# Transformer block with attention, mLSTM and Winograd-style gated feed-forward, final norm

A Trainium2 kernel in Tile, and a series of changes to it. Each change is traced through the code, then its result is given.

The kernel splits the fp32 operands of its projections into a high and a low part and forms each of those products from three matmuls that accumulate in PSUM. Attention and mLSTM heads come first, and work from a `queue` of generators is interleaved with the projections through `slot()`. The gate and up projections then run 22 blocks as seven-product Winograd multiplications: `left_factors` streams weight combinations through `raw`, `whi` and `wlo` tiles, `h2_sums` supplies the activation combinations, and `after` adds the products up. Activated blocks go to the DRAM tiles `actv` and `actd` by deferred `keep` calls; `variant` and `Gated` load them back for the down projection, which uses seven products for the first 16 blocks and plain ones for the rest. Tracked reads and writes of tiles, slot counts per tag and semaphores placed from them order the engines and the DMAs.

## The inputs

The reference program's inputs, by name, type and shape:

~~~text
x: float32 [1, 512, 2048]
norm1_g: float32 [1, 2048]
w_in: float32 [1, 2048, 6152]
conv_w: float32 [1, 4, 1024]
conv_b: float32 [1, 1024]
b_igate: float32 [1, 4]
b_fgate: float32 [1, 4]
mnorm_g: float32 [1, 4, 256]
lambda_q1: float32 [1, 64]
lambda_k1: float32 [1, 64]
lambda_q2: float32 [1, 64]
lambda_k2: float32 [1, 64]
subln_g: float32 [1, 128]
w_out: float32 [1, 2048, 2048]
norm2_g: float32 [1, 2048]
w_gate: float32 [1, 2048, 5632]
w_up: float32 [1, 2048, 5632]
w_down: float32 [1, 5632, 2048]
final_g: float32 [2048]
~~~

## The kernel

This version passes the check below. Parts that the changes do not touch are left out, as marked.

~~~python
import math
from contextlib import ExitStack
from functools import partial
from itertools import chain
import concourse.bass as bass
import concourse.tile as tile
from concourse import mybir
F32 = mybir.dt.float32
F32R = mybir.dt.float32r
AF = mybir.ActivationFunctionType
ALU = mybir.AluOpType
AX = mybir.AxisListType
S = 512
D = 2048
KT = D // 128
NFB = 5632 // 256
NWARM = 9
NSP = 4
CHUNKS = [4, 2]
EPS = 1e-6
CAP = 15.0
LAM_INIT = 0.8 - 0.6 * math.exp(0.0)
PACK = [("g2", 16), ("mg", 8), ("sg", 1), ("cw", 32), ("cb", 8), ("bg", 8),
        ("lam", 256), ("ident", 128), ("tri", 128), ("ones", 128)]
PACK_N = sum(n for _, n in PACK)
def build(nc, tc, ctx, a, out):
    def pool(name, bufs, **kw):
        return ctx.enter_context(tc.tile_pool(name=name, bufs=bufs, **kw))
# ... lines 29 to 32 left out
    PS = bass.MemoryType.PSUM
    def banks_of(*pools):
        st = ExitStack()
        return st, [st.enter_context(tc.tile_pool(name=n, bufs=b, space=PS, reuse_waits="tile")) for n, b in pools]
    psum = list(banks_of(("acc", 4), ("aux", 4)))
    dram = pool("dr", 1, space=bass.MemoryType.DRAM)
    def stage(*pools):
        st = ExitStack()
        return st, [st.enter_context(tc.tile_pool(name=n, bufs=b, reuse_waits="tile")) for n, b in pools]
    early, (pT, pS) = stage(("pt", 10), ("ps", 35))
    uid = [0]
    def nm(p):
        uid[0] += 1
        return f"{p}_{uid[0]}"
    def tA():
        return pa.tile([128, 512], F32R, tag="A", name=nm("A"))
    def tS(dt=F32):
        return pS.tile([128, 516], dt, tag="S", name=nm("S"))
    def tT(dt=F32):
        return pT.tile([128, 512], dt, tag="T", name=nm("T"))
    def tacc():
        return psum[1][0].tile([128, 512], F32, tag="acc", name=nm("acc"))
    def taux():
        return psum[1][1].tile([128, 512], F32, tag="aux", name=nm("aux"))
    def tc_(n, p=128, name="c"):
        return cp.tile([p, n], F32, tag=nm("t" + name), name=nm(name))
    def tsm(n, p=128, tag="sm"):
        return pc.tile([p, n], F32, tag=tag, name=nm(tag), bufs=1 if n > 64 else 6 if n == 1 else 2)
    junk = tc_(512, name="junk")
    V, SC, G, PE = nc.vector, nc.scalar, nc.gpsimd, nc.tensor
# ... lines 63 to 74 left out
    def split(hi, lo, src, scale=None):
        if scale is None:
            SC.copy(hi, src)
            V.tensor_tensor(lo, src, hi.bitcast(F32), ALU.subtract)
        else:
            SC.activation(hi, src, AF.Copy, scale=scale)
            V.scalar_tensor_tensor(lo, src, scale, hi.bitcast(F32), ALU.mult, ALU.subtract)
    seq, issued, used, limit = [], [], [0], [0]
    LA = 2
    def issue():
        src, n = seq[len(issued)]
        raw = pW.tile([128, 1024], F32, tag="raw", name=nm("raw"), bufs=7)
        hi = pW.tile([128, 1024], F32R, tag="whi", name=nm("whi"))
        lo = pW.tile([128, 1024], F32R, tag="wlo", name=nm("wlo"))
# ... lines 89 to 97 left out
    def granule():
        i = used[0]
        used[0] += 1
        while len(issued) <= min(i + LA, limit[0] - 1):
            issue()
        g = issued[i]
        issued[i] = None
        return g
    queue = []
    def fill(gen, steps, slots):
        queue.append([gen, steps / slots, 0.0])
    now = [0]
    def slot():
        now[0] += 1
        if queue:
            f = queue[0]
            f[2] += f[1]
            while f[2] >= 1.0 - 1e-9:
                f[2] -= 1.0
                if next(f[0], StopIteration) is StopIteration:
                    queue.pop(0)
                    break
    def drain():
        while queue:
            for _ in queue[0][0]:
                pass
            queue.pop(0)
    def three(acc, lh, ll, rh, rl, first, last):
        PE.matmul(acc, lh, rh, start=first, stop=False)
        PE.matmul(acc, lh, rl, start=False, stop=False)
        PE.matmul(acc, ll, rh, start=False, stop=last)
    def proj_tok(ng, n, xh, xl, evac, at=None):
        accs = [tacc() for _ in range(4)]
        for g in range(ng):
# ... lines 132 to 134 left out
            for tt in range(4):
# ... lines 136 to 143 left out
                slot()
    def proj_feat(xh, xl, banks, done):
        for g in range(4):
            wh, wl = granule()
            for f in range(2):
                for j in range(4):
# ... lines 150 to 152 left out
                    PE.matmul(banks[f], wh[:, cs], xh[k], start=first, stop=False)
                    PE.matmul(banks[f], wh[:, cs], xl[k], start=False, stop=False)
                    PE.matmul(banks[f], wl[:, cs], xh[k], start=False, stop=last)
                    if j % 2 == 1:
                        if last:
                            done(f)
                        slot()
    def rsqrt(dst, var, n):
# ... lines 161 to 165 left out
        if n == 1:
            V.scalar_tensor_tensor(t, r0, r0, var, ALU.mult, ALU.mult)
        else:
            V.tensor_tensor(t, r0, r0, ALU.mult)
            V.tensor_tensor(t, t, var, ALU.mult)
        V.tensor_scalar(t, t, -0.5, 1.5, ALU.mult, ALU.add)
        V.tensor_tensor(dst, r0, t, ALU.mult)
    def row_broadcast(dst, col):
        ps = taux()
        for tt in range(4):
            b = tsm(128, tag="rb")
            V.tensor_scalar(b, ones, col[:, tt:tt + 1], None, ALU.mult)
            PE.matmul(ps[:, tt * 128:tt * 128 + 128], b, ident, start=True, stop=True)
        SC.copy(dst, ps)
    xh, xl, xrs = [None] * KT, [None] * KT, [None] * KT
    ssum = tS()[:, :512]
    def load_x(kts):
        for kt in kts:
            xr = tS()[:, :512]
            nc.sync.dma_start(xr, a["xT"][kt])
            xh[kt], xl[kt] = tA(), tA()
            split(xh[kt], xl[kt], xr, scale=g1[:, kt:kt + 1])
            xrs[kt] = xr
    def squares(kts):
        for kt in kts:
            if kt == 0:
                SC.activation(ssum, xrs[kt], AF.Square)
            else:
                sq = tT()
                SC.activation(sq, xrs[kt], AF.Square)
                V.tensor_tensor(ssum, ssum, sq, ALU.add)
    neglam = tc_(1, name="neglam")
    sg8 = tc_(1, name="sg8")
    def scalars():
        lm = tsm(128, tag="lm")
        V.tensor_tensor(lm[:, 0:64], c["lam"][:, 0:64], c["lam"][:, 64:128], ALU.mult)
        V.tensor_tensor(lm[:, 64:128], c["lam"][:, 128:192], c["lam"][:, 192:256], ALU.mult)
        ls = tsm(2, tag="ls")
        V.tensor_reduce(ls, lm.rearrange("p (a d) -> p a d", a=2), AX.X, ALU.add)
        le = tsm(2, tag="le")
        SC.activation(le, ls, AF.Exp)
        V.tensor_tensor(neglam, le[:, 1:2], le[:, 0:1], ALU.subtract)
        V.tensor_scalar(neglam, neglam, -LAM_INIT, None, ALU.add)
        V.tensor_scalar(sg8, c["sg"], 1.0 - LAM_INIT, None, ALU.mult)
# ... lines 210 to 213 left out
    def stats1():
        ps = taux()
        for tt in range(4):
            PE.matmul(ps[:, tt:tt + 1], ssum[:, tt * 128:tt * 128 + 128], ones[:, 0:1], start=True, stop=True)
        var = tsm(4, tag="var")
        V.tensor_scalar(var, ps[:, 0:4], 1.0 / D, EPS, ALU.mult, ALU.add)
        rsqrt(rstd, var, 4)
        V.tensor_scalar(hrstd, rstd, 0.5, None, ALU.mult)
        row_broadcast(bc1, rstd)
        for i in range(2):
            nc.sync.dma_start(rot[i], a["rot"][i])
            V.tensor_tensor(rot[i], rot[i], bc1, ALU.mult)
    def rope(acc):
        xs, r = tT(), tT()
        for b in range(4):
            o = b ^ 1
            SC.copy(xs[b * 32:b * 32 + 32, :], acc[o * 32:o * 32 + 32, :])
        V.tensor_tensor(r, acc, rot[0], ALU.mult)
        V.tensor_tensor(xs, xs, rot[1], ALU.mult)
        V.tensor_tensor(r, r, xs, ALU.add)
        return r
    C = (slice(0, 64), slice(64, 128))
    def queries(acc):
        r = rope(acc)
        res = []
        for i in range(2):
            t = tS(F32R)[:, :512]
            SC.copy(t[C[i], :], r[C[i], :])
            V.tensor_tensor(t[C[1 - i], :], r[C[i], :], t[C[i], :].bitcast(F32), ALU.subtract)
            res.append(t)
        return res
    def keys(acc):
        r = rope(acc)
        his, los = [], []
        for i in range(2):
            t, l = tS(F32R)[:, :512], tS(F32R)[:, :512]
            SC.copy(t[C[i], :], r[C[i], :])
            G.tensor_copy(t[C[1 - i], :], t[C[i], :])
            V.tensor_tensor(l[C[i], :], r[C[i], :], t[C[i], :].bitcast(F32), ALU.subtract)
            G.tensor_copy(l[C[1 - i], :], l[C[i], :])
            his.append(t)
            los.append(l)
        return his + los
    def av_proj(at=None):
        res = []
        def evac(tt, acc):
            t = tS()
            SC.activation(t[:, :512], acc, AF.Copy, scale=rstd[:, tt:tt + 1])
            res.append(t)
        proj_tok(8, 512, xh, xl, evac, at)
        return res
# ... lines 265 to 267 left out
    def attention():
# ... lines 269 to 271 left out
        def scores(i):
            h, qt = divmod(i, 4)
            q, k = heads[h][1]
            w = qt * 128 + 128
# ... lines 276 to 298 left out
        def turn(i):
            qt = i % 4
            w = qt * 128 + 128
            e = E.pop(i)[0]
            pt = taux()
            for k in range(qt + 1):
                PE.transpose(pt[:, k * 128:k * 128 + 128], e[:, k * 128:k * 128 + 128], ident)
            aT[i] = tT()
            SC.copy(aT[i][:, :w], pt[:, :w])
        def values(i):
            h, qt = divmod(i, 4)
            w = qt * 128 + 128
            if qt == 0:
                po[h] = taux()
            t = aT.pop(i)
            hs = slice(h % 4 * 128, h % 4 * 128 + 128)
            for k in range(qt + 1):
# ... lines 316 to 318 left out
            if qt == 3:
                ot = tS()
                SC.copy(ot[:, :512], po.pop(h))
                ots.append(ot)
        def factors(g):
            cs = slice(g * 16, g * 16 + 16)
            var = tsm(16, tag="var16")
            V.tensor_tensor(var, ss[:, cs], r0[:, cs], ALU.mult)
            V.tensor_tensor(var, var, r0[:, cs], ALU.mult)
            V.tensor_scalar(var, var, 1.0 / 128, EPS, ALU.mult, ALU.add)
            sc = tsm(16, tag="sc16")
            rsqrt(sc, var, 16)
            V.tensor_tensor(r0[:, cs], sc, r0[:, cs], ALU.mult)
        def normed(h):
            on = tT()
            V.tensor_tensor(on.rearrange("p (a d) -> p a d", a=4), ots[h][:, :512].rearrange("p (a d) -> p a d", a=4),
                            r0[:, h * 4:h * 4 + 4].unsqueeze(2).broadcast_to([128, 4, 128]), ALU.mult)
            ots[h] = None
            return on
        def out(on):
            ps = taux()
            for qt in range(4):
                qs = slice(qt * 128, qt * 128 + 128)
                PE.transpose(ps[:, qs], on[:, qs], ident)
            hf = tS()
            SC.activation(hf[:, :512], ps, AF.Copy, scale=sg8)
            haf.append(hf)
        on = {}
        for i in range(41):
# ... lines 348 to 350 left out
            for g in range(2):
                h = i - g * 16 - 21
                if 0 <= h < 4:
                    out(on.pop(g * 4 + h))
                if 0 <= h + 1 < 4:
                    on[g * 4 + h + 1] = normed(g * 4 + h + 1)
# ... lines 357 to 371 left out
    limit[0] = len(seq)
    b0 = 4 * NSP
    for nb in CHUNKS[:-1]:
        seq += [(a["w_d"][b, n], 1024) for n in range(4) for b in range(b0, b0 + nb)]
        b0 += nb
    def start(g):
        if g == 0:
# ... lines 379 to 381 left out
            issue()
            nc.sync.dma_start(pk, a["pack"])
        if g < 6:
            load_x((2 * g + 4, 2 * g + 5))
        if g > 0:
            squares((2 * g - 2, 2 * g - 1) if g < 6 else range(10, 16) if g == 6 else ())
        if g == 3:
            scalars()
# ... lines 390 to 399 left out
    for h in range(8):
        banks = [tacc(), tacc()]
        qk = []
        proj_feat(xh, xl, banks, lambda f: qk.append((queries, keys)[f](banks[f])))
        heads.append((now[0], qk))
    mvh = [[None, None] for _ in range(4)]
    mvl = [[None, None] for _ in range(4)]
    gsb = tc_(32, name="gsb")
    def mv_tiles(tt, pr):
        if mvh[tt][pr] is None:
            for m, x in ((mvh, 1.0), (mvl, 0.0)):
                m[tt][pr] = tS(F32R)[:, :516].rearrange("p (a d) -> p a d", a=2)
                SC.activation(m[tt][pr][:, :, 256:258], ones[:, 0:4].rearrange("p (a d) -> p a d", a=2), AF.Copy, scale=x)
        return mvh[tt][pr], mvl[tt][pr]
# ... lines 414 to 430 left out
    def gates():
# ... lines 432 to 438 left out
        cr = tsm(16, tag="gc")
        V.scalar_tensor_tensor(cr, u1, -1.0, e, ALU.add, ALU.subtract)
        ru = tsm(16, tag="gr")
        V.reciprocal(ru, u1)
        V.tensor_tensor(cr, cr, ru, ALU.mult)
        lf = tsm(16, tag="glf")
        SC.activation(lf, u1, AF.Ln)
        V.tensor_tensor(lf, cr, lf, ALU.subtract)
        yield
        ps = taux()
        PE.matmul(ps[:, 0:16], tri, lf, start=True, stop=True)
        PE.matmul(ps[:, 16:32], ones, lf, start=True, stop=True)
        F = tc_(32, name="F")
# ... lines 452 to 454 left out
        V.scalar_tensor_tensor(u.rearrange("p (t g) -> p t g", g=4), thv[:, :, 0:4], CAP,
                               F[:, 0:16].rearrange("p (t g) -> p t g", g=4), ALU.mult, ALU.subtract)
        yield
        ps = taux()
# ... lines 459 to 461 left out
        M = tsm(128, p=16, tag="Mr")
        V.tensor_tensor_scan(M, ur, ur, -3.0e38, ALU.max, ALU.max)
        dg = tsm(16, p=16, tag="dg")
        V.tensor_scalar(dg, ident[0:16, 0:16], M[:, 127:128], None, ALU.mult)
        yield
        ps = taux()
        PE.matmul(ps[:, 0:16], ones[0:16, :], dg, start=True, stop=True)
        um = tsm(16, tag="um")
        V.tensor_copy(um, ps[:, 0:16])
        cc = tsm(16, tag="cc")
        V.memset(cc[:, 0:4], 0.0)
        for i in range(1, 4):
            p_, n_ = slice(4 * i - 4, 4 * i), slice(4 * i, 4 * i + 4)
            V.tensor_tensor(cc[:, n_], cc[:, p_], um[:, p_], ALU.max)
            V.tensor_tensor(cc[:, n_], cc[:, n_], tot[:, p_], ALU.add)
        V.tensor_tensor(dg, cc[0:16, :], ident[0:16, 0:16], ALU.mult)
        ccol = tsm(1, p=16, tag="ccol")
        V.tensor_reduce(ccol, dg, AX.X, ALU.add)
        V.tensor_scalar(M, M, ccol, None, ALU.max)
        md = dram.tile([16, 128], F32, name="md")
        nc.sync.dma_start(md, M)
        gt["md"] = md
        yield
# ... lines 485 to 492 left out
        for J in range(4):
            for I in range(J, 4):
                d = bias[:, (J * 4 + I) * 4:(J * 4 + I) * 4 + 4]
                if I == J:
                    V.tensor_copy(d, u[:, 4 * J:4 * J + 4])
                else:
                    q = (J * 4 + I - 1) * 4
                    V.tensor_tensor(d, bias[:, q:q + 4], tot[:, 4 * I - 4:4 * I], ALU.add)
# ... lines 501 to 523 left out
    def mlstm(h, q, k):
# ... lines 525 to 527 left out
        mbv = mb.rearrange("p (i t) -> p i t", i=4)
        nc.sync.dma_start(mbv, src)
        mmv = mm.rearrange("p (i t) -> p i t", i=4)
        G.affine_select(mmv, mbv, pattern=[[0, 4], [1, 128]], compare_op=ALU.is_ge, fill=1e30, base=0,
# ... lines 532 to 535 left out
        for p in range(2):
            P = {}
            for j2 in range(p + 1):
                s = taux()
                for J in (2 * j2, 2 * j2 + 1):
                    ks = slice(J * 128, J * 128 + 128)
                    qr = slice(p * 256, p * 256 + 256)
                    three(s[:, J % 2 * 256:J % 2 * 256 + 256], k[0][:, ks], k[1][:, ks], q[0][:, qr], q[1][:, qr],
                          True, True)
                d, hi, lo = tT(), tT(F32R), tT(F32R)
                for J in (2 * j2, 2 * j2 + 1):
                    for I in (2 * p, 2 * p + 1):
                        if I >= J:
                            b = (J * 4 + I) * 4 + h
                            o = J % 2 * 256 + I % 2 * 128
                            SC.activation(d[:, o:o + 128], (mmv if I == J else mbv)[:, I, :], AF.Exp,
                                          scale=-1.0, bias=gt["bias"][:, b:b + 1])
                            P[J, I] = hi[:, o:o + 128], lo[:, o:o + 128]
                for cs in (slice(0, 512),) if j2 < p else (slice(0, 256), slice(384, 512)):
                    V.scalar_tensor_tensor(d[:, cs], s[:, cs], qs, d[:, cs], ALU.mult, ALU.mult)
                    split(hi[:, cs], lo[:, cs], d[:, cs])
                yield
            yield
            for I in (2 * p, 2 * p + 1):
                ps = taux()
                for J in range(I + 1):
                    three(ps[:, 0:258], *P[J, I], mvh[J][h // 2][:, h % 2, :], mvl[J][h // 2][:, h % 2, :],
                          J == 0, J == I)
# ... lines 564 to 572 left out
    for h in range(4):
        banks = [tacc(), tacc()]
        qk = []
        proj_feat(xh, xl, banks, lambda f: qk.append(conv(banks[f], 2 * h + f)))
        drain()
        fill(mlstm(h, *qk), 15, 15.5 if h < 3 else 24)
    msc = tc_(16, name="msc")
    def mnorm():
        V.reciprocal(rr, rr)
        var = tsm(16, tag="var16")
        V.tensor_tensor(var, mss, rr, ALU.mult)
        V.tensor_tensor(var, var, rr, ALU.mult)
        V.tensor_scalar(var, var, 1.0 / 256, EPS, ALU.mult, ALU.add)
        rsqrt(msc, var, 16)
        V.tensor_tensor(msc, msc, rr, ALU.mult)
        V.tensor_scalar(msc, msc, 0.5, None, ALU.mult)
    hmT = []
    def mo_proj(ch):
        hm = []
        def evac(tt, acc):
            t = tS()
            SC.activation(t[:, :512], acc, AF.Tanh, scale=hrstd[:, tt:tt + 1])
            for hh in range(2):
                h = 2 * ch + hh
                cs = slice(hh * 256, hh * 256 + 256)
                V.tensor_scalar(t[:, cs], t[:, cs], 1.0, msc[:, tt * 4 + h:tt * 4 + h + 1], ALU.add, ALU.mult)
                V.tensor_tensor(t[:, cs], t[:, cs], num[h][tt // 2][:, (tt % 2) * 256:(tt % 2) * 256 + 256], ALU.mult)
            hm.append(t)
        def at(g):
            if ch == 0 and g == 6:
                drain()
                mnorm()
        proj_tok(8, 512, xh, xl, evac, at)
        return hm
    def hm_split(ch, hm):
        for j in range(4):
            ps = taux()
            for tt in range(4):
                PE.transpose(ps[:, tt * 128:tt * 128 + 128], hm[tt][:, j * 128:j * 128 + 128], ident)
            hi, lo = tA(), tA()
            split(hi, lo, ps, scale=c["mg"][:, ch * 4 + j:ch * 4 + j + 1])
            hmT.append((hi, lo))
            yield
    hm0 = mo_proj(0)
    def ha_split():
        for hf in haf:
            hi, lo = tA(), tA()
            split(hi, lo, hf[:, :512])
            haT.append((hi, lo))
            yield
# ... lines 623 to 626 left out
    x1d = dram.tile([4, 4, 128, 512], F32, name="x1d")
# ... lines 628 to 631 left out
        def __init__(self, i):
            self.i = i
        def __getitem__(self, k):
            return (haT + hmT)[k][self.i]
    def tX(dt=F32):
        return late[1].tile([128, 512], dt, tag="x", name=nm("x"), bufs=12)
    def tH(n):
        if n < 2:
            return late[2].tile([128, 512], F32R, tag="h", name=nm("h"), bufs=28)
        return tA()
    def h2_sums(n, xs, ms):
        v = xs.rearrange("p (m j t c) -> p m j t c", m=2, j=2, t=2)
        X = lambda j, t: v[:, ms, j - 1, t - 1, :]
        def put(name, src):
            if name not in h2[n]:
                h2[n][name] = tH(n), tH(n)
            hi, lo = (t.rearrange("p (m c) -> p m c", m=2)[:, ms] for t in h2[n][name])
            split(hi, lo, src)
        def tmp():
            return tX().rearrange("p (m c) -> p m c", m=2)[:, ms]
        put("X11", X(1, 1))
        T1, T2 = tmp(), tmp()
        V.tensor_tensor(T1, X(1, 2), X(1, 1), ALU.subtract)
        V.tensor_tensor(T2, X(2, 2), T1, ALU.subtract)
        put("T2", T2)
        yield
        V.tensor_tensor(X(1, 2), X(2, 2), X(1, 2), ALU.subtract)
        put("T3", X(1, 2))
        put("T1", T1)
        put("X21", X(2, 1))
        yield
        V.tensor_tensor(X(2, 1), X(2, 1), T2, ALU.subtract)
        put("T4", X(2, 1))
        put("X22", X(2, 2))
        yield
    def h2_turn(n, xs, x1, j):
        ps = taux()
        for tt in range(4):
            PE.transpose(ps[:, tt * 128:tt * 128 + 128], x1[tt][:, j * 128:j * 128 + 128], ident)
        SC.activation(xs[:, j * 512:j * 512 + 512], ps, AF.Copy, scale=c["g2"][:, n * 4 + j:n * 4 + j + 1])
    def tXS():
        return late[3].tile([128, 2048], F32, tag="xs", name=nm("xs"), bufs=1)
    def h2_split(n, x1):
        xs = tXS()
        for j in range(4):
            h2_turn(n, xs, x1, j)
            yield
        yield from h2_sums(n, xs, slice(0, 2))
    def open_late():
        drain()
        early.close()
        st, pools = stage(("lx", 1), ("lh", 1), ("ls", 1))
        late.extend([st] + pools)
    for n in range(4):
        x1 = []
        def load_x1():
            for tt in range(4):
                t = tX()
                x1.append(t)
                V.tensor_copy(t[:, 0:1], msc[:, 0:1])
                nc.sync.dma_start(t, a["x"][tt * 128:tt * 128 + 128, n * 512:n * 512 + 512])
        def at(g):
            if g == 4:
                if n == 0:
                    open_late()
                load_x1()
        def evac(tt, acc):
            t = x1[tt]
            V.tensor_tensor(t, acc, t, ALU.add)
            SC.activation(junk, t, AF.Square, accum_out=ss2[:, tt * 4 + n:tt * 4 + n + 1])
            G.dma_start(x1d[tt, n], t)
        proj_tok(8, 512, Rows(0), Rows(1), evac, at)
        drain()
        if n < 3:
            fill(h2_split(n, x1), 7, 16)
    def col_stats(dst, ss):
        var = tsm(4, tag="var")
        V.tensor_reduce(var, ss.rearrange("p (a b) -> p a b", a=4), AX.X, ALU.add)
        V.tensor_scalar(var, var, 1.0 / D, EPS, ALU.mult, ALU.add)
        rsqrt(dst, var, 4)
    rstd2 = tc_(4, name="rstd2")
    bc2 = bc1
    actd = dram.tile([2, NFB, 2, 128, 512], F32, name="actd")
    actv = dram.tile([2, 7, 2 * NSP, 128, 512], F32, name="actv")
    LAP = 2
    ORDER = ["P1", "P6", "P7", "P5", "P2", "P4", "P3"]
    RIGHT = {"P1": "X11", "P6": "T2", "P7": "T3", "P5": "T1", "P2": "X21", "P4": "T4", "P3": "X22"}
    def tW(tag, dt=F32, bufs=3):
        return pW.tile([128, 1024], dt, tag=tag, name=nm(tag), bufs=bufs)
    DOWN = ["P1", "P5", "P3", "P7", "P2", "P6", "P4"]
    more = []
    def tR():
        return more[1].tile([128, 1024], F32, tag="raw2", name=nm("raw2"), bufs=7)
    def left_factors():
        def loads(w, g):
            r = []
            for q in range(4):
                t = tW("raw", bufs=7)
                nc.sync.dma_start(t, a[w][g, q])
                r.append(t)
            return r
        def parts(src):
            hi, lo = tW("whi", F32R), tW("wlo", F32R)
            split(hi, lo, src)
            return hi, lo
        todo = [(w, g) for g in range(NFB) for w in ("w_g", "w_u")]
        nxt = loads(*todo[0])
        for i in range(len(todo)):
            w11, w12, w21, w22 = nxt
            yield parts(w11)
            s1 = tW("raw", bufs=7)
            V.tensor_tensor(s1, w21, w22, ALU.add)
            V.tensor_tensor(w21, w11, w21, ALU.subtract)
            V.tensor_tensor(w11, s1, w11, ALU.subtract)
            yield parts(w11)
            yield parts(w21)
            yield parts(s1)
            if i + 1 < len(todo):
                nxt = loads(*todo[i + 1])
            yield parts(w12)
            yield parts(w22)
            V.tensor_tensor(w12, w12, w11, ALU.subtract)
            yield parts(w12)
        def load(u, i, h):
            j, n = ((0, 0), (0, 1), (1, 1), (1, 0))[i]
            t = tR() if (h if u else i > 1) else tW("raw", bufs=7)
            nc.sync.dma_start(t, a["w_ds"][u // 2, u % 2, j, n, h])
            return t
        order = [(u, i, h) for u in range(2 * NSP) for i in range(4) for h in range(2)]
        got = {}
        pos = [0]
        def upto(k):
            while pos[0] < min(k, len(order)):
                got[order[pos[0]]] = load(*order[pos[0]])
                pos[0] += 1
        upto(4)
        for u in range(2 * NSP):
            for pi, name in enumerate(DOWN):
                if u or pi:
                    upto(8 * u + (8, 8, 8, 10, 10, 12, 14)[pi])
                for h in range(2):
                    B11, B12, B22, B21 = (got.get((u, i, h)) for i in range(4))
                    t, o = {"P1": (B11, None), "P5": (B11, B12), "P3": (B22, None), "P7": (B12, B22),
                            "P2": (B21, None), "P6": (B11, B22), "P4": (B21, B11)}[name]
                    if o is not None:
                        V.tensor_tensor(t, t, o, ALU.add)
                    yield parts(t)
    gen = left_factors()
    ahead = []
    def factor(lap=LAP):
        while len(ahead) <= lap:
            ahead.append(next(gen, None))
        return ahead.pop(0)
    def product(bank, w, name, ms=range(8)):
        for m in ms:
            cs = slice(m * 128, m * 128 + 128)
            xs = slice(m % 2 * 256, m % 2 * 256 + 256)
            hi, lo = (t[:, xs] for t in h2[m // 2][name])
            PE.matmul(bank, w[0][:, cs], hi, start=m == 0, stop=False)
            PE.matmul(bank, w[0][:, cs], lo, start=False, stop=False)
            PE.matmul(bank, w[1][:, cs], hi, start=False, stop=m == 7)
    def stats2():
        col_stats(rstd2, ss2)
        yield
        row_broadcast(bc2, rstd2)
        yield
    st2 = stats2()
    L, R = slice(0, 256), slice(256, 512)
    cur_v = {}
    more_a, nAA = [], [0]
    def tAA():
        nAA[0] += 1
        if (nAA[0] - 1) % 38 < 32:
            return tA()
        return more_a[0].tile([128, 512], F32R, tag="aa", name=nm("aa"))
    def variant(ci, name, into):
        v = ["P1", "P7", "P2", "P4", "P5", "P6", "P3"].index(name)
        into[name] = []
        for h in range(2):
            into[name].append((tAA(), tAA()))
            for p in range(2):
                nc.sync.dma_start(into[name][h][p].bitcast(F32), actv[p, v, 2 * ci + h])
    later = []
    def group(scale, done, first=False, last=False):
        banks = {}
        ps, u, C1, C2 = (tX() for _ in range(4))
        def bank(name):
            if name not in banks:
                banks[name] = (tacc, taux)[len(banks) % 2]()[:, L]
            return banks[name]
        def add(out_, name, other):
            V.tensor_tensor(out_, banks[name], other, ALU.add)
        def after(name):
            if later and name in ("P1", "P6", "P7", "P2"):
                later.pop(0)()
            if name == "P1":
                SC.copy(ps[:, L], banks[name])
            if name == "P6":
                add(u[:, L], name, ps[:, L])
            if name == "P7":
                add(u[:, R], name, u[:, L])
            if name == "P5":
                add(C2[:, R], name, u[:, R])
                add(ps[:, R], name, u[:, L])
            if name == "P2":
                add(C1[:, L], name, ps[:, L])
            if name == "P4":
                add(C2[:, L], name, u[:, R])
                done(1, C2)
            if name == "P3":
                add(C1[:, R], name, ps[:, R])
                done(0, C1)
        order = list(ORDER)
        if first:
            xs = tXS()
            ws = {}
            for i, name in enumerate(order[:3]):
                ws[name] = factor(0)
                product(bank(name), ws[name], name_of(name), range(6))
                if i < 2:
                    for j in (2 * i, 2 * i + 1):
                        h2_turn(3, xs, x1, j)
                    for _ in h2_sums(3, xs, slice(i, i + 1)):
                        pass
            for name in order[:3]:
                product(bank(name), ws[name], name_of(name), range(6, 8))
                after(name)
            order = order[3:]
            next(st2)
        for name in order:
            w = factor()
            product(bank(name), w, name_of(name))
            if first and name == "P2":
                next(st2)
            after(name)
            if last:
                i = {"P1": 0, "P6": 1, "P5": 2, "P4": 3}.get(name)
                if i is not None:
                    variant(0, DOWN[i], cur_v)
    def name_of(p):
        return RIGHT[p]
    for g in range(NFB):
        sl = [None, None]
        def gate(i, t):
            V.tensor_tensor(t, t, bc2, ALU.mult)
            SC.activation(t, t, AF.Silu)
            sl[i] = t
        def up(i, t):
            V.tensor_tensor(t, t, sl[i], ALU.mult)
            def halves(t):
                hi, lo = tX(F32R)[:, :t.shape[1]], t.bitcast(F32R)
                split(hi, lo, t)
                return hi, lo
            if g >= 4 * NSP:
                def keep(t, g=g, i=i):
                    for p, r in enumerate(halves(t)):
                        G.dma_start(actd[p, g, i], r.bitcast(F32))
                later.append(partial(keep, t))
                return
            sl[i] = t
            if i == 1:
                return
            C1, C2 = sl
            Sa, Sb = tX(), tX()
            V.tensor_tensor(Sa[:, L], C1[:, R], C2[:, R], ALU.subtract)
            V.tensor_tensor(Sa[:, R], Sa[:, L], C1[:, L], ALU.subtract)
            V.tensor_tensor(Sb[:, L], C2[:, L], Sa[:, R], ALU.add)
            V.tensor_tensor(C1[:, R], C1[:, L], C1[:, R], ALU.subtract)
            cs = slice(g % 2 * 256, g % 2 * 256 + 256)
            def keep(k, t, g=g, cs=cs):
                for p, r in enumerate(halves(t)):
                    r = r.bitcast(F32)
                    if k == 6:
                        G.dma_start(actv[p, 6, g // 2, :, cs], r)
                    else:
                        G.dma_start(actv[p, k:k + 2, g // 2, :, cs].rearrange("v p c -> p v c"),
                                    r.rearrange("p (v c) -> p v c", v=2))
            later.extend(partial(keep, k, t) for k, t in ((0, C1), (2, C2), (4, Sa), (6, Sb[:, L])))
        group(None, gate, first=g == 0)
        group(None, up, last=g == NFB - 1)
    for f in later:
        f()
    late[0].close()
# ... lines 915 to 918 left out
    class Gated:
        def __init__(self, b0, nb):
            self.b0, self.nb, self.got = b0, nb, []
        def more(self, new):
            if len(self.got) < 2 * self.nb:
                b = self.b0 + len(self.got) // 2
                for i in range(2):
                    self.got.append((new(), new()))
                    for p in range(2):
                        nc.sync.dma_start(self.got[-1][p].bitcast(F32), actd[p, b, i])
    M = [{}, {}]
    psum[0].close()
    pst, (pP1,) = banks_of(("p1", 2))
    psum[:] = banks_of(("pair", 2))
    chunks = [Gated(4 * NSP, CHUNKS[0]), Gated(4 * NSP + CHUNKS[0], CHUNKS[1])]
    NEXT = {(0, 3): 0, (0, 5): 1, (1, 1): 2, (1, 2): 3, (1, 3): 4, (1, 4): 5, (1, 5): 6}
    def product_down(banks, w, name, h, fresh_, done_):
        for m in range(2):
            rs = slice(m * 512, m * 512 + 512)
            hi, lo = got_v[name][h]
            for tt in range(2):
                ts = slice(m * 256 + tt * 128, m * 256 + tt * 128 + 128)
                three(banks[tt], hi[:, ts], lo[:, ts], w[0][:, rs], w[1][:, rs],
                      fresh_ and h == 0 and m == 0, done_ and h == 1 and m == 1)
    for u in range(2 * NSP):
        ci, dg = divmod(u, 2)
        if dg == 0:
            cur_v = [cur_v if ci == 0 else cur_v[1], {}]
        got_v = cur_v[0]
        for pi, name in enumerate(DOWN):
            if u == 0 and pi < 3:
                variant(0, DOWN[4 + pi], got_v)
            nxt = NEXT.get((dg, pi))
            if nxt is not None:
                if ci + 1 < NSP:
                    variant(ci + 1, DOWN[nxt], cur_v[1])
                elif nxt < CHUNKS[0]:
                    chunks[0].more(tAA)
            if name == "P1":
                if ci == 0:
                    M[dg][name] = pP1.tile([128, 1024], F32, tag="p1", name=nm("p1"))
                bank, fresh_, done_ = M[dg][name], ci == 0, ci == NSP - 1
            else:
                bank, fresh_, done_ = psum[1][0].tile([128, 1024], F32, tag="pair", name=nm("pair")), True, True
            banks = bank[:, 0:512], bank[:, 512:1024]
            for h in range(2):
                product_down(banks, factor(), name, h, fresh_, done_)
            if name == "P1":
                continue
            if ci == 0:
                M[dg][name] = pM.tile([128, 1024], F32, tag="M", name=nm("M"), bufs=12)
                SC.copy(M[dg][name], bank)
            else:
                V.tensor_tensor(M[dg][name], bank, M[dg][name], ALU.add)
    psum[0].close()
    psum[:] = banks_of(("acc", 4))
# ... lines 975 to 977 left out
    x1 = [[None] * 4 for _ in range(4)]
    def combine(dg):
        P1, P2, P3, P4, P5, P6, P7 = (M[dg][f"P{i}"] for i in range(1, 8))
        def out_(t, i, n):
            for tl in range(2):
                tt = 2 * i + tl
                x1[tt][2 * dg + n] = t[:, tl * 512:tl * 512 + 512]
                SC.activation(x1[tt][2 * dg + n], x1[tt][2 * dg + n], AF.Copy, scale=rstd2[:, tt:tt + 1])
                G.dma_start(x1[tt][2 * dg + n], x1d[tt, 2 * dg + n], accum_op=ALU.add)
        V.tensor_tensor(P2, P2, P1, ALU.add)
        out_(P2, 0, 0)
        V.tensor_tensor(P6, P6, P1, ALU.add)
        yield
        V.tensor_tensor(P7, P7, P6, ALU.add)
        V.tensor_tensor(P4, P4, P7, ALU.add)
        out_(P4, 1, 0)
        yield
        V.tensor_tensor(P3, P3, P5, ALU.add)
        V.tensor_tensor(P3, P3, P6, ALU.subtract)
        out_(P3, 0, 1)
        yield
        V.tensor_tensor(P5, P5, P7, ALU.subtract)
        out_(P5, 1, 1)
        yield
    def tB():
        return pB.tile([128, 512], F32R, tag="b", name=nm("b"), bufs=14)
    ssf = tc_(16, name="ssf")
    class Part:
        def __init__(self, g, i):
            self.g, self.i = g, i
        def __getitem__(self, k):
            return self.g.got[k][self.i]
    spare = iter([tAA] * 22 + [tB] * 14 + [tAA] * 4)
    def tL():
        return next(spare)()
    wL = [[], []], [[], []], [[], []], [[], []]
    def last_weights():
        for b in range(CHUNKS[-1]):
            for n in range(4):
                r = tW("raw", bufs=7)
                nc.sync.dma_start(r, a["w_d"][NFB - CHUNKS[-1] + b, n])
                yield
                for j in range(2):
                    hi, lo = tL(), tL()
                    split(hi, lo, r[:, j * 512:j * 512 + 512])
                    wL[n][0].append(hi)
                    wL[n][1].append(lo)
                yield
# ... lines 1026 to 1028 left out
    for n in range(4):
        def evac(tt, acc):
            t = x1[tt][n]
            V.scalar_tensor_tensor(t, acc, rstd2[:, tt:tt + 1], t, ALU.mult, ALU.add)
        def at(g):
            if g < 2:
                next(steps)
            if n > 0 and (n, g) != (3, 3):
                next(wait, None)
                if n > 1:
                    next(wait, None)
            if n == 3 and g >= nb - 2:
                chunks[1].more(tL)
        proj_tok(nb, 512, Part(q, 0), Part(q, 1), evac, at)
# ... lines 1043 to 1045 left out
    nk = 2 * CHUNKS[-1]
    while len(act.got) < nk:
        act.more(tL)
    act = act.got
    fg = []
    for i in range(2):
        t = tW("raw", bufs=7)
        nc.sync.dma_start(t, a["final_g"][:, i * 1024:i * 1024 + 1024].broadcast_to([128, 1024]))
        fg += [t[:, 0:512], t[:, 512:1024]]
    for tt in range(4):
# ... lines 1056 to 1071 left out
        for n in (0, 3, 1, 2):
            if n == 3:
                V.scalar_tensor_tensor(xt[n], xt[n], r, fg[n], ALU.mult, ALU.mult)
            elif n < 2:
                SC.activation(xt[n], xt[n], AF.Copy, scale=r)
            else:
                V.tensor_scalar(xt[n], xt[n], r, None, ALU.mult)
            nc.sync.dma_start(out[ts, n * 512:n * 512 + 512], xt[n])
    last.close()
    mst.close()
    psum[0].close()
    pst.close()
def _layout(np, inp):
# ... lines 1085 to 1087 left out
    def cols(v):
        return np.asarray(v).reshape(-1, 128).T
    def tok(w, n):
        k = w.shape[0]
        return w.reshape(k // 256, 2, 128, w.shape[1] // n, n).transpose(3, 0, 2, 1, 4).reshape(
            w.shape[1] // n, k // 256, 128, 2 * n)
    def blocks(w):
        return w.reshape(8, 2, 128, w.shape[1] // 256, 2, 128).transpose(3, 4, 1, 2, 0, 5).reshape(
            w.shape[1] // 256, 4, 128, 1024)
    def feat(w):
        return w.reshape(4, 4, 128, w.shape[1] // 256, 256).transpose(3, 0, 2, 1, 4).reshape(
            w.shape[1] // 256, 4, 128, 1024)
# ... lines 1100 to 1105 left out
    wd = inp["w_down"][0].reshape(NFB, 2, 128, 4, 512).transpose(0, 3, 2, 1, 4).reshape(NFB, 4, 128, 1024)
    wds = inp["w_down"][0][:NSP * 1024].reshape(NSP, 2, 2, 2, 128, 2, 2, 512).transpose(0, 5, 3, 6, 1, 4, 2, 7).reshape(
        NSP, 2, 2, 2, 2, 128, 1024)
    pos = np.arange(S, dtype=f32)
    inv = f32(10000.0) ** (-np.arange(32, dtype=f32) / f32(32))
    ang = pos[:, None] * inv[None, :]
    cos, sin = np.cos(ang).T.astype(f32), np.sin(ang).T.astype(f32)
    rot = np.stack([np.concatenate([cos] * 4), np.concatenate([-sin, sin, -sin, sin])])
    def row(v):
        return np.broadcast_to(np.asarray(v).reshape(1, -1), (128, np.asarray(v).size))
# ... lines 1116 to 1119 left out
    i = np.arange(128)
    parts = {
        "g2": cols(inp["norm2_g"][0]), "mg": cols(inp["mnorm_g"][0]),
        "sg": cols(inp["subln_g"][0]), "cw": cw, "cb": cb,
# ... lines 1124 to 1127 left out
    }
    pack = np.concatenate([parts[n] for n, _ in PACK], axis=1)
    arrays = {
        "x": x, "xT": x.T.reshape(KT, 128, S), "pack": pack, "rot": rot, "g1": cols(inp["norm1_g"][0]), "final_g": inp["final_g"].reshape(1, D),
        "w_b": tok(wb, 512), "w_mv": tok(np.concatenate([mi, mf, mvw], axis=1), 344), "w_mqk": feat(wmqk), "w_aqk": feat(waqk),
        "w_o": tok(wo, 512), "w_g": blocks(inp["w_gate"][0]), "w_u": blocks(inp["w_up"][0]), "w_d": wd, "w_ds": wds,
    }
    return {k: np.ascontiguousarray(v) for k, v in arrays.items()}
def program(arrays):
    from contextlib import ExitStack
    import concourse.bacc as bacc
    nc = bacc.Bacc("TRN2", target_bir_lowering=False, num_devices=1, dynamic_dma_scratch_size=2048)
    a = {k: nc.dram_tensor(f"in_{k}_dram", v.shape, mybir.dt.from_np(v.dtype), kind="ExternalInput").ap()
         for k, v in arrays.items()}
    out = nc.dram_tensor("out_0_dram", (S, D), F32, kind="ExternalOutput").ap()
    with tile.TileContext(nc) as tc, ExitStack() as ctx:
        build(nc, tc, ctx, a, out)
    return nc, {f"in_{k}_dram": v for k, v in arrays.items()}
def kernel(**inputs):
    import numpy as np
    from concourse.bass_utils import run_bass_kernel_spmd
    nc, feed = program(_layout(np, {k: np.asarray(v) for k, v in inputs.items()}))
    r = run_bass_kernel_spmd(nc, [feed], core_ids=[0])
    return r.results[0]["out_0_dram"].reshape(1, S, D)
~~~

## The check

Each version is built for the chip and then run in the instruction-level simulator with its race detector on. The run must end, and the outputs must be finite and agree with the reference within bounds. A version can fail by a data race (a PSUM bank conflict among them), a semaphore race, a deadlock, NaN or inf, wrong values, a read of memory that it has not written, or a refusal by the build. The simulator fills memory that was never written with NaN and refuses most reads of bytes that still belong to an earlier tile. Tile gives a tile its slot at its first write; tiles of one tag take their slots in the order in which the code first writes them, while other ready work may be reordered; a deadlock over slots is found when the kernel is built.

## Change 1, to the kernel above

~~~diff
--- before.py
+++ after.py
@@ -725,9 +725,11 @@
     def left_factors():
         def loads(w, g):
             r = []
-            for q in range(4):
+            for q, q2 in ((0, None), (2, 3), (0, 2), (1, None), (3, None)):
                 t = tW("raw", bufs=7)
                 nc.sync.dma_start(t, a[w][g, q])
+                if q2 is not None:
+                    G.dma_start(t, a[w][g, q2], accum_op=ALU.add)
                 r.append(t)
             return r
         def parts(src):
@@ -737,20 +739,17 @@
         todo = [(w, g) for g in range(NFB) for w in ("w_g", "w_u")]
         nxt = loads(*todo[0])
         for i in range(len(todo)):
-            w11, w12, w21, w22 = nxt
+            w11, s1, s3, w12, w22 = nxt
             yield parts(w11)
-            s1 = tW("raw", bufs=7)
-            V.tensor_tensor(s1, w21, w22, ALU.add)
-            V.tensor_tensor(w21, w11, w21, ALU.subtract)
-            V.tensor_tensor(w11, s1, w11, ALU.subtract)
+            V.tensor_tensor(w11, w11, s1, ALU.add)
             yield parts(w11)
-            yield parts(w21)
+            yield parts(s3)
             yield parts(s1)
             if i + 1 < len(todo):
                 nxt = loads(*todo[i + 1])
             yield parts(w12)
             yield parts(w22)
-            V.tensor_tensor(w12, w12, w11, ALU.subtract)
+            V.tensor_tensor(w12, w12, w11, ALU.add)
             yield parts(w12)
         def load(u, i, h):
             j, n = ((0, 0), (0, 1), (1, 1), (1, 0))[i]
@@ -821,9 +820,9 @@
             return banks[name]
         def add(out_, name, other):
             V.tensor_tensor(out_, banks[name], other, ALU.add)
+        def less(out_, name, other):
+            V.tensor_tensor(out_, banks[name], other, ALU.subtract)
         def after(name):
-            if later and name in ("P1", "P6", "P7", "P2"):
-                later.pop(0)()
             if name == "P1":
                 SC.copy(ps[:, L], banks[name])
             if name == "P6":
@@ -831,12 +830,12 @@
             if name == "P7":
                 add(u[:, R], name, u[:, L])
             if name == "P5":
-                add(C2[:, R], name, u[:, R])
-                add(ps[:, R], name, u[:, L])
+                less(C2[:, R], name, u[:, R])
+                V.tensor_tensor(ps[:, R], u[:, L], banks[name], ALU.subtract)
             if name == "P2":
                 add(C1[:, L], name, ps[:, L])
             if name == "P4":
-                add(C2[:, L], name, u[:, R])
+                less(C2[:, L], name, u[:, R])
                 done(1, C2)
             if name == "P3":
                 add(C1[:, R], name, ps[:, R])
~~~

The change builds the gate and up factors from five loads, two summed by accumulating DMAs, flips signs in the P5 and P4 steps of `after`, and drops the `later.pop(0)()` call there. Two things are to be checked: whether each product in `after`, P6 included, is combined with its factor's sign, and whether every deferred `keep` writes `actd` and `actv` before `variant` reads and frees its `x` slot in time.

Name the tiles `a[w][g, 0]` to `a[w][g, 3]` A11, A12, A21, A22. P6 now multiplies A11+A21+A22 by T2 and P7 multiplies A11+A21 by T3. P1−P6+P7 equals −(A21·X11+A22·T2), which the `less` steps of P5 and P4 undo. P6 still runs `add(u[:, L], name, ps[:, L])`, so `u[:, L]` holds P1+P6 and the quadrants built on it are wrong.

Each up group with `g < 4 * NSP` defers four `keep` calls on C1, C2, Sa and Sb of tag `x`. Only `for f in later:` after the loop calls them, behind even the first four `variant` calls, which read `actv`. The tag has 12 slots.

At P5 of the up group of g = 2, g = 0 and 1 hold 8, the gate pair 2, `ps` and `u` 2, so `less(C2[:, R], name, u[:, R])` gets none. The gate pair and `u` are last read beside this C2 and C1; `ps` with C1, behind C2 in the tag. Each `keep` first writes a new `hi`, also behind C2. Nothing frees a slot: the build deadlocks before any value exists.

Verdict: it deadlocks.

Result: the version deadlocked.

~~~text
DeadlockException: Deadlock detected!
Tile A_2767_17484 (needed by I-17486, InstDMACopy from kernel.py::812) is waiting for a slot of tag 'A' of pool 'pa' (bufs=32); all of that tag's slots are held by A_1359_7014, A_1360_7015, A_1363_7022, A_1364_7023, A_1368_7045, A_1369_7046, A_1370_7049, A_1371_7050, A_1372_7053, A_1373_7054, A_1374_7070, A_1375_7071, A_1376_7074, A_1377_7075, A_1405_7265, A_1406_7266, A_1409_7273, A_1410_7274, A_1411_7278, A_1412_7279, A_1413_7282, A_1414_7283, A_1415_7286, A_1416_7287, A_1417_7291, A_1418_7292, A_1419_7295, A_1420_7296, A_2760_17446, A_2761_17447, A_2762_17450, A_2763_17451.
[cut]
~~~

## Change 2, to the kernel above

~~~diff
--- before.py
+++ after.py
@@ -725,9 +725,11 @@
     def left_factors():
         def loads(w, g):
             r = []
-            for q in range(4):
+            for q, q2 in ((0, None), (2, 3), (0, 2), (1, None), (3, None)):
                 t = tW("raw", bufs=7)
                 nc.sync.dma_start(t, a[w][g, q])
+                if q2 is not None:
+                    G.dma_start(t, a[w][g, q2], accum_op=ALU.add)
                 r.append(t)
             return r
         def parts(src):
@@ -737,20 +739,17 @@
         todo = [(w, g) for g in range(NFB) for w in ("w_g", "w_u")]
         nxt = loads(*todo[0])
         for i in range(len(todo)):
-            w11, w12, w21, w22 = nxt
+            w11, s1, s3, w12, w22 = nxt
             yield parts(w11)
-            s1 = tW("raw", bufs=7)
-            V.tensor_tensor(s1, w21, w22, ALU.add)
-            V.tensor_tensor(w21, w11, w21, ALU.subtract)
-            V.tensor_tensor(w11, s1, w11, ALU.subtract)
+            V.tensor_tensor(w11, w11, s1, ALU.add)
             yield parts(w11)
-            yield parts(w21)
+            yield parts(s3)
             yield parts(s1)
             if i + 1 < len(todo):
                 nxt = loads(*todo[i + 1])
             yield parts(w12)
             yield parts(w22)
-            V.tensor_tensor(w12, w12, w11, ALU.subtract)
+            V.tensor_tensor(w12, w12, w11, ALU.add)
             yield parts(w12)
         def load(u, i, h):
             j, n = ((0, 0), (0, 1), (1, 1), (1, 0))[i]
@@ -821,18 +820,20 @@
             return banks[name]
         def add(out_, name, other):
             V.tensor_tensor(out_, banks[name], other, ALU.add)
+        def less(out_, name, other):
+            V.tensor_tensor(out_, banks[name], other, ALU.subtract)
         def after(name):
             if later and name in ("P1", "P6", "P7", "P2"):
                 later.pop(0)()
             if name == "P1":
                 SC.copy(ps[:, L], banks[name])
             if name == "P6":
-                add(u[:, L], name, ps[:, L])
+                V.tensor_tensor(u[:, L], ps[:, L], banks[name], ALU.subtract)
             if name == "P7":
                 add(u[:, R], name, u[:, L])
             if name == "P5":
-                add(C2[:, R], name, u[:, R])
-                add(ps[:, R], name, u[:, L])
+                less(C2[:, R], name, u[:, R])
+                V.tensor_tensor(ps[:, R], u[:, L], banks[name], ALU.subtract)
             if name == "P2":
                 add(C1[:, L], name, ps[:, L])
             if name == "P4":
~~~

The change forms two weight sums of `left_factors` with accumulating DMAs, replaces its subtractions by additions, and adjusts how `after` combines P6 and P5. Two things are to be checked: whether each accumulating `G.dma_start` runs after the `nc.sync` load of its `raw` tile and before that tile's readers, and whether the signs in `after` for P6, P5 and P4 match the factors `left_factors` now yields.

`loads` fills a `raw` tile by `nc.sync.dma_start` and, for s1 and s3, issues `G.dma_start` with `accum_op=ALU.add` on the same tile; `parts` and `V.tensor_tensor` read it later in the code. The Trainium skill, "DMA: Bandwidth & Descriptors", states that an accumulate must wait for the earlier DMA's semaphore. Both write one tile, so the tracked dependences place that wait and order the tile's readers behind both DMAs. This place holds.

Call the four weight tiles A11, A12, A21, A22. P1 is A11·X11, P6 is (A11+A21+A22)·T2, P7 is (A11+A21)·T3, with T2 = X22−X12+X11 and T3 = X22−X12. So `u[:, R]` = P1−P6+P7 = −(A21·X11+A22·T2). P5−`u[:, R]` gives A21·X12+A22·X22, as wanted.

P4 is A22·(X21−T2), so A21·X11+A22·X21 is P4−`u[:, R]`. The line under P4 stays `add(C2[:, L], name, u[:, R])`, which yields A22·X21−2·A22·T2−A21·X11. `done(1, C2)` hands this to `gate` and `up`, so the second feature half of every block is wrong for tokens 0 to 255.

Verdict: it gives wrong values.

Result: the version gave wrong values.

~~~text
output 0 (1, 512, 2048): relative error 9.263e-01 (under 2e-2 is asked for); farthest at (0, 10, 430): -51.711490631103516 for 90.38969421386719
~~~

## Change 3, to the kernel above

~~~diff
--- before.py
+++ after.py
@@ -725,9 +725,11 @@
     def left_factors():
         def loads(w, g):
             r = []
-            for q in range(4):
+            for q, q2 in ((0, None), (2, 3), (0, 2), (1, None), (3, None)):
                 t = tW("raw", bufs=7)
                 nc.sync.dma_start(t, a[w][g, q])
+                if q2 is not None:
+                    G.dma_start(t, a[w][g, q2], accum_op=ALU.add)
                 r.append(t)
             return r
         def parts(src):
@@ -737,20 +739,17 @@
         todo = [(w, g) for g in range(NFB) for w in ("w_g", "w_u")]
         nxt = loads(*todo[0])
         for i in range(len(todo)):
-            w11, w12, w21, w22 = nxt
+            w11, s1, s3, w12, w22 = nxt
             yield parts(w11)
-            s1 = tW("raw", bufs=7)
-            V.tensor_tensor(s1, w21, w22, ALU.add)
-            V.tensor_tensor(w21, w11, w21, ALU.subtract)
-            V.tensor_tensor(w11, s1, w11, ALU.subtract)
+            V.tensor_tensor(w11, w11, s1, ALU.add)
             yield parts(w11)
-            yield parts(w21)
+            yield parts(s3)
             yield parts(s1)
             if i + 1 < len(todo):
                 nxt = loads(*todo[i + 1])
             yield parts(w12)
             yield parts(w22)
-            V.tensor_tensor(w12, w12, w11, ALU.subtract)
+            V.tensor_tensor(w12, w12, w11, ALU.add)
             yield parts(w12)
         def load(u, i, h):
             j, n = ((0, 0), (0, 1), (1, 1), (1, 0))[i]
@@ -821,22 +820,24 @@
             return banks[name]
         def add(out_, name, other):
             V.tensor_tensor(out_, banks[name], other, ALU.add)
+        def less(out_, name, other):
+            V.tensor_tensor(out_, banks[name], other, ALU.subtract)
         def after(name):
             if later and name in ("P1", "P6", "P7", "P2"):
                 later.pop(0)()
             if name == "P1":
                 SC.copy(ps[:, L], banks[name])
             if name == "P6":
-                add(u[:, L], name, ps[:, L])
+                V.tensor_tensor(u[:, L], ps[:, L], banks[name], ALU.subtract)
             if name == "P7":
                 add(u[:, R], name, u[:, L])
             if name == "P5":
-                add(C2[:, R], name, u[:, R])
-                add(ps[:, R], name, u[:, L])
+                less(C2[:, R], name, u[:, R])
+                V.tensor_tensor(ps[:, R], u[:, L], banks[name], ALU.subtract)
             if name == "P2":
                 add(C1[:, L], name, ps[:, L])
             if name == "P4":
-                add(C2[:, L], name, u[:, R])
+                less(C2[:, L], name, u[:, R])
                 done(1, C2)
             if name == "P3":
                 add(C1[:, R], name, ps[:, R])
~~~

The change forms two weight sums of `left_factors` with accumulating DMAs, replaces its subtractions by additions, and turns the P6, P5 and P4 steps of `after` into subtractions. Two things are to be checked: whether these subtractions, operand order included, undo the signs of the factors now yielded, and whether five `raw` tiles per `loads` call, written by two queues, fit the ring of seven without a circular wait.

With weight tiles A11, A12, A21, A22, the yields for P1, P6, P7, P5, P2, P4, P3 are A11, A11+A21+A22, A11+A21, A21+A22, A12, A22 and A12+A11+A21+A22. `h2_sums` gives T1 = X12−X11, T2 = X22−T1, T3 = X22−X12, T4 = X21−T2. So `u[:, R]` = P1−P6+P7 = −(A21·X11+A22·T2). P4−`u[:, R]` is A21·X11+A22·X21, P5−`u[:, R]` is A21·X12+A22·X22, P3+`u[:, L]`−P5 is A11·X12+A12·X22. With P1+P2, all four quadrants are right.

When `loads` runs for the next item, w11, w12 and w22 still have readers. Four of seven slots take four loads; the fifth, the new w22, waits for one of these three, at the latest for the old w22, last read by the P4 split. That split needs the `whi` and `wlo` slots of P7, whose product stands earlier, and nothing from the new w22.

The two accumulates follow loads two and three, ahead of the waiting one. The shared tile supplies the semaphore wait that the Trainium skill, "DMA: Bandwidth & Descriptors", asks for. No circle forms.

Verdict: it passes the check.

Result: the version passed the check.

## Change 4, to the kernel above

~~~diff
--- before.py
+++ after.py
@@ -718,7 +718,7 @@
     RIGHT = {"P1": "X11", "P6": "T2", "P7": "T3", "P5": "T1", "P2": "X21", "P4": "T4", "P3": "X22"}
     def tW(tag, dt=F32, bufs=3):
         return pW.tile([128, 1024], dt, tag=tag, name=nm(tag), bufs=bufs)
-    DOWN = ["P1", "P5", "P3", "P7", "P2", "P6", "P4"]
+    DOWN = ["P1", "P3", "P6", "P5", "P7", "P4", "P2"]
     more = []
     def tR():
         return more[1].tile([128, 1024], F32, tag="raw2", name=nm("raw2"), bufs=7)
@@ -752,30 +752,35 @@
             yield parts(w22)
             V.tensor_tensor(w12, w12, w11, ALU.subtract)
             yield parts(w12)
-        def load(u, i, h):
-            j, n = ((0, 0), (0, 1), (1, 1), (1, 0))[i]
-            t = tR() if (h if u else i > 1) else tW("raw", bufs=7)
-            nc.sync.dma_start(t, a["w_ds"][u // 2, u % 2, j, n, h])
+        def load(u, h, i, ring):
+            j, n, j2, n2 = ((0, 0, 0, 0), (1, 1, 1, 1), (0, 0, 0, 1), (1, 1, 0, 1), (1, 0, 1, 0))[i]
+            ci, dg = divmod(u, 2)
+            t = ring()
+            nc.sync.dma_start(t, a["w_ds"][ci, dg, j, n, h])
+            if (j, n) != (j2, n2):
+                G.dma_start(t, a["w_ds"][ci, dg, j2, n2, h], accum_op=ALU.add)
             return t
-        order = [(u, i, h) for u in range(2 * NSP) for i in range(4) for h in range(2)]
+        order = [(u, i, h) for u in range(2 * NSP) for i in range(5) for h in range(2)]
         got = {}
         pos = [0]
         def upto(k):
             while pos[0] < min(k, len(order)):
-                got[order[pos[0]]] = load(*order[pos[0]])
+                u, i, h = order[pos[0]]
+                got[u, i, h] = load(u, h, i, tR if h and (u, i) != (0, 0) else lambda: tW("raw", bufs=7))
                 pos[0] += 1
-        upto(4)
+        upto(2)
         for u in range(2 * NSP):
+            k = 10 * u
             for pi, name in enumerate(DOWN):
                 if u or pi:
-                    upto(8 * u + (8, 8, 8, 10, 10, 12, 14)[pi])
+                    upto(k + (14 if pi == 0 else 16 if pi < 6 else 20))
                 for h in range(2):
-                    B11, B12, B22, B21 = (got.get((u, i, h)) for i in range(4))
-                    t, o = {"P1": (B11, None), "P5": (B11, B12), "P3": (B22, None), "P7": (B12, B22),
-                            "P2": (B21, None), "P6": (B11, B22), "P4": (B21, B11)}[name]
-                    if o is not None:
-                        V.tensor_tensor(t, t, o, ALU.add)
-                    yield parts(t)
+                    B11, B22, T1, T3, B21 = (got.get((u, i, h)) for i in range(5))
+                    if name == "P6":
+                        V.tensor_tensor(B22, B22, T1, ALU.add)
+                    if name == "P4":
+                        V.tensor_tensor(B22, B22, B21, ALU.add)
+                    yield parts({"P1": B11, "P3": B22, "P6": B22, "P5": T1, "P7": T3, "P4": B22, "P2": B21}[name])
     gen = left_factors()
     ahead = []
     def factor(lap=LAP):
~~~

The change reorders `DOWN`, loads five down-projection tiles per half with two summed by accumulating DMAs, and updates `B22` in place for P6 and P4. Two things are to be checked: whether each `raw` and `raw2` slot that `upto` reuses has had its last reader yielded, with `tR` first called once `more` is filled, and whether the in-place sums give every name in the new `DOWN` its factor.

`order` gives each u ten tiles: h = 0 and (0, 0, 1) take `raw`, the rest `raw2`, seven slots each. Through `upto(16)` at u = 0, `raw` takes nine, two of them B11 already split for P1, and `raw2` seven. At P2, B21 and three next tiles are live per ring, plus two: six. At the next P1, five plus two; after it, six plus one. No load outruns a reader.

The groups pop 308 factors with two ahead, so the generator then rests at its second P1 yield. `tR` is first called on the next resumption, where the kernel above also first calls it.

B22 is split for P3, gains T1 = B11+B12 for P6, and gains B21 for P4; P5, P7 and P2 take T1, B22+B12 and B21. Each add follows the split of the old value, and each accumulating DMA writes its load's tile, so it is ordered behind that load. With `variant` supplying A22, A11−A21 and A21−A22−A11 for P4, P7 and P6, `combine`'s P4+P7+P6+P1 is A21·B11+A22·B21. `variant`, `M` and `combine` go by name, and both loops walk `DOWN`, so each factor meets its product.

Verdict: it passes the check.

Result: the version passed the check.
